# Two transformer blocks: RWKV mixing, gated feed-forward, attention, convolutional feed-forward

A Trainium2 kernel in Tile, and a series of changes to it. Each change is traced through the code, then its result is given.

The kernel carries 256 tokens of width 1024 in two resident tiles `x[0]` and `x[1]` through the stages `ffn1`, `mix`, `ffn2`, attention and convolution. `Stream` brings weights in by DMA, splits the projection weights into a high and a low part, and `mm3` and `mm3x` sum three products in PSUM. `ffn` walks the hidden features group by group, calls `hook` after each group, and in the last group calls `done` for every token tile and half. In `conv_stage`, `prep` finishes the first layer norm of `x[1]` (`attn_stage` has finished that of `x[0]`), `hook` applies its gain and bias to `x[i]` at group 0, and `done` forms the residual sum, the final norm and the store. The order between engines comes from tracked accesses to each tile, and a tile's slot is freed when its last accessor is done.

## The inputs

The reference program's inputs, by name, type and shape:

~~~text
x: float32 [1, 256, 1024]
norm_ffn1: float32 [1, 1024]
ffn1_gate: float32 [1, 1024, 2816]
ffn1_up: float32 [1, 1024, 2816]
ffn1_down: float32 [1, 2816, 1024]
norm_mix: float32 [1, 1024]
w_in: float32 [1, 1024, 3328]
sb_q_norm: float32 [1, 64]
sb_k_norm: float32 [1, 64]
sb_out_norm: float32 [1, 512]
rw_mu: float32 [1, 1792]
rw_w0: float32 [1, 512]
rw_w2: float32 [1, 64, 512]
rw_a0: float32 [1, 512]
rw_a2: float32 [1, 64, 512]
rw_g2: float32 [1, 128, 512]
rw_k_k: float32 [1, 512]
rw_k_a: float32 [1, 512]
rw_r_k: float32 [1, 8, 64]
rw_ln_w: float32 [1, 512]
rw_ln_b: float32 [1, 512]
w_out: float32 [1, 1024, 1024]
norm_ffn2: float32 [1, 1024]
ffn2_gate: float32 [1, 1024, 2816]
ffn2_up: float32 [1, 1024, 2816]
ffn2_down: float32 [1, 2816, 1024]
c_2: float32 [1, 1024]
ctx_2: float32 [1, 256, 1024]
c_ctx_2: float32 [1024]
w_mod_2: float32 [1, 1024, 6144]
b_mod_2: float32 [1, 6144]
w_in_2: float32 [1, 1024, 3584]
b_in_2: float32 [1, 3584]
attn_sink_2: float32 [1, 8]
q_norm_g_2: float32 [1, 64]
k_norm_g_2: float32 [1, 64]
w_branch_a_2: float32 [1, 512, 1024]
w_branch_b_2: float32 [1, 512, 1024]
w_out_2: float32 [1, 1024, 1024]
ln1_g_2: float32 [1, 1024]
ln1_b_2: float32 [1, 1024]
w_up_2: float32 [1, 1024, 5632]
conv_w_2: float32 [1, 3, 5632]
conv_b_2: float32 [1, 5632]
w_down_2: float32 [1, 2816, 1024]
ln2_g_2: float32 [1, 1024]
ln2_b_2: float32 [1, 1024]
~~~

## The kernel

This version passes the check below. Parts that the changes do not touch are left out, as marked.

~~~python
import math
from contextlib import ExitStack
import numpy as np
import concourse.bass as bass
import concourse.tile as tile
from concourse import mybir
F32 = mybir.dt.float32
F32R = mybir.dt.float32r
I32 = mybir.dt.int32
AF = mybir.ActivationFunctionType
ALU = mybir.AluOpType
AX = mybir.AxisListType
D = 1024
DFF = 2816
T = 256
RMS_EPS = 1e-6
HP = 1
PEV = 3
class Env:
    pass
class Stream:
    def __init__(self, e, ahead=3, dma_ahead=6):
        self.e, self.ahead, self.dma_ahead = e, ahead, dma_ahead
        self.src, self.raw, self.parts = [], {}, {}
        self.nd = self.ns = 0
        self.pool = set()
    def add(self, ap, kt, cols, use=None):
        self.src.append((ap, kt, cols, use))
        return len(self.src) - 1
    def stage(self):
        self.pool |= set(range(len(self.src), len(self.src) + NPOOL))
    def load(self, i):
        e, nc = self.e, self.e.nc
        while self.nd < len(self.src) and self.nd <= i + self.dma_ahead:
            ap, kt, cols, _ = self.src[self.nd]
            t = e.wraw.tile([128, kt, cols], F32, tag="raw", name="raw")
            nc.sync.dma_start(t, ap)
            self.raw[self.nd] = t
            self.nd += 1
    def prefetch(self, i):
        e, nc = self.e, self.e.nc
        self.load(i)
        while self.ns < len(self.src) and self.ns <= i + self.ahead:
# ... lines 44 to 49 left out
            hi = e.wsp.tile([128, kt, cols], F32R, tag="whi", name="whi")
            lo = e.wsp.tile([128, kt, cols], F32R, tag="wlo", name="wlo")
            with e.tc.high_priority(HP):
                nc.scalar.copy(hi, raw)
                eng = nc.gpsimd if self.ns in self.pool or self.ns % PEV == 0 else nc.vector
                eng.tensor_tensor(lo, raw, hi.bitcast(F32), op=ALU.subtract)
            self.parts[self.ns] = (hi, lo)
            self.ns += 1
    def get(self, i):
        self.prefetch(i)
        return self.parts.pop(i)
def split_tiles(pool, name, tag=None, bufs=None):
    return [pool.tile([128, 4, T], F32R, tag=tag or f"{name}{h}", name=f"{name}{h}", bufs=bufs) for h in range(2)]
def kblock(w, k0, kt, c0, cols):
    return w[k0 * 128:(k0 + kt) * 128, c0:c0 + cols].rearrange("(k p) f -> p k f", p=128)
def mm3(nc, out, lh, ll, rh, rl, start, stop):
    nc.tensor.matmul(out, lh, rh, start=start, stop=False)
    nc.tensor.matmul(out, lh, rl, start=False, stop=False)
    nc.tensor.matmul(out, ll, rh, start=False, stop=stop)
def rsqrt(e, v, shape, tag, bufs=None):
    nc = e.nc
    if shape[1] == 1:
        vh = e.small.tile(shape, F32, tag=tag + "h", name="rs_h")
        nc.vector.tensor_scalar(vh, v, -0.5, None, op0=ALU.mult)
    s = e.small.tile(shape, I32, tag=tag + "i", name="rs_i", bufs=bufs)
    nc.vector.tensor_scalar(s, v.bitcast(I32), 1, None, op0=ALU.logical_shift_right)
    y = e.small.tile(shape, F32, tag=tag + "y", name="rs_y", bufs=bufs and 2)
    nc.vector.tensor_scalar(y.bitcast(I32), s, -1.0, float(0x5F3759DF), op0=ALU.mult, op1=ALU.add)
    for _ in range(3):
        t = e.small.tile(shape, F32, tag=tag + "t", name="rs_t", bufs=bufs)
        if shape[1] == 1:
            nc.vector.scalar_tensor_tensor(t, y, vh, y, op0=ALU.mult, op1=ALU.mult)
        else:
            nc.vector.tensor_tensor(t, y, y, op=ALU.mult)
            nc.vector.scalar_tensor_tensor(t, t, -0.5, v, op0=ALU.mult, op1=ALU.mult)
        y2 = e.small.tile(shape, F32, tag=tag + "y", name="rs_y", bufs=bufs and 2)
        nc.vector.scalar_tensor_tensor(y2, t, 1.5, y, op0=ALU.add, op1=ALU.mult)
        y = y2
    return y
def split_T(e, src, half, i, dst_h, dst_l, k0=0, ps=None):
    nc = e.nc
    n = src.shape[1] // 128
    if ps is None:
        ps = e.psw.tile([128, n, 128], F32, tag="wk", name="ps_T")
# ... lines 94 to 96 left out
    nc.scalar.copy(dh, ps)
    nc.vector.tensor_tensor(dl, ps, dh.bitcast(F32), op=ALU.subtract)
def stats(e, x):
    return [e.small.tile([128, 2, 6], F32, tag="st", name="st", bufs=4) for _ in x]
def rms_vec(e, x, st, g, t):
    nc = e.nc
    mv = e.small.tile([128, 2], F32, tag="mv", name="mv")
    nc.vector.bn_aggr(mv, st)
    v = e.small.tile([128, 1], F32, tag="v1", name="v1")
    nc.vector.scalar_tensor_tensor(v, mv[:, 0:1], mv[:, 0:1], mv[:, 1:2], op0=ALU.mult, op1=ALU.add)
    nc.vector.tensor_scalar(v, v, RMS_EPS, None, op0=ALU.add)
    r = rsqrt(e, v, [128, 1], "r1")
    for h in range(2):
        sl = slice(h * 512, (h + 1) * 512)
        nc.vector.scalar_tensor_tensor(t[:, sl], x[:, sl], r, g[:, sl], op0=ALU.mult, op1=ALU.mult)
def rms_norm_T(e, x, sts, i, xn, dst_h, dst_l):
    t = e.xn0 if i == 0 else xn()
    if i == 1:
        rms_vec(e, x[i], sts[i], e.g, t)
    for h in range(2):
        split_T(e, t[:, h * 512:(h + 1) * 512], h, i, dst_h, dst_l)
def early_norm(e, x, sts, i):
    if i == 0:
        e.xn0 = e.xp.tile([128, D], F32, tag="xn0", name="xn0")
        rms_vec(e, x[0], sts[0], e.g, e.xn0)
def load_gain(e, row):
    e.g = e.xp.tile([128, D], F32, tag="gB", name="gB")
    e.nc.sync.dma_start(e.g, row.partition_broadcast(128))
FF_W = 256
def ff_blocks(e, wg, wu, wd, c_u=0, extra=lambda m: None):
    s = e.stream
    plan = []
# ... lines 129 to 138 left out
def ffn(e, p, plan, xh, xl, prep, act, done, hook=lambda group: None):
    nc, s = e.nc, e.stream
    y = None
    nj = FF_W // 128
    hs = []
    for gi, (g, u, d) in enumerate(plan):
        hh = p.tile([128, nj, T], F32R, tag="hh", name="hh", bufs=3)
        hl = p.tile([128, nj, T], F32R, tag="hl", name="hl", bufs=3)
        if gi == 0:
            tok = token_first(e, lambda: p.tile([128, FF_W], F32, tag="tok", name="tok"), g, xh, xl, prep)
        ps = [e.psw.tile([128, 2, T], F32, tag="wk", name="ps_gu") for _ in range(nj)]
        for n, bl in enumerate((g, u)):
            if gi == 0 and n == 0:
                continue
            for kb in range(2):
                wh, wl = s.get(bl[kb])
                for k in range(4):
                    for j in range(nj):
                        js = slice(j * 128, (j + 1) * 128)
                        mm3(nc, ps[j][:, n, :], wh[:, k, js], wl[:, k, js],
                            xh[kb][:, k, :], xl[kb][:, k, :], kb + k == 0, kb == 1 and k == 3)
        if gi == 0:
            y = [[e.psa.tile([128, 512], F32, tag="acc", name="y") for _ in range(2)] for _ in range(2)]
            for j in range(nj):
                for i in range(2):
                    nc.tensor.transpose(ps[j][:, 0, i * 128:(i + 1) * 128], tok[i][:, j * 128:(j + 1) * 128], e.ident)
        for j in range(nj):
            act(ps[j], gi * nj + j, hh[:, j, :], hl[:, j, :])
        hs += [(hh[:, j, :], hl[:, j, :]) for j in range(nj)]
        last = gi == len(plan) - 1
        if d:
            if last:
                db = [s.get(b) for b in d]
                order = [(j, i, half) for i in range(2) for half in range(2) for j in range(len(d))]
            else:
                db = [None] * nj
                order = [(j, i, half) for j in range(nj) for i in range(2) for half in range(2)]
            for j, i, half in order:
                if db[j] is None:
                    db[j] = s.get(d[j])
                wh, wl = db[j]
                fs, ts = slice(half * 512, (half + 1) * 512), slice(i * 128, (i + 1) * 128)
                mm3x(nc, y[i][half], hs[j][0][:, ts], hs[j][1][:, ts], wh[:, 0, fs], wl[:, 0, fs],
                     gi == 1 and j == 0, last and j == len(d) - 1)
                if last and j == len(d) - 1:
                    done(i, half, y[i][half])
            hs = hs[nj:]
        hook(gi)
def token_first(e, tmp, g, xh, xl, prep):
    nc = e.nc
    tok, parts = [], []
    for i in range(2):
        prep(i)
        ps = e.psa.tile([128, FF_W], F32, tag="acc", name="ps_tok")
# ... lines 193 to 204 left out
def mm3x(nc, out, xh, xl, wh, wl, start, stop):
    nc.tensor.matmul(out, xh, wh, start=start, stop=False)
    nc.tensor.matmul(out, xh, wl, start=False, stop=False)
    nc.tensor.matmul(out, xl, wh, start=False, stop=stop)
def swiglu_act(e, p):
    nc = e.nc
    def act(ps, j, h_h, h_l):
        sg = p.tile([128, T], F32, tag="sg", name="sg")
        nc.scalar.activation(sg, ps[:, 0, :], AF.Silu)
        h = p.tile([128, T], F32, tag="h", name="h")
        nc.vector.tensor_tensor(h, sg, ps[:, 1, :], op=ALU.mult)
        nc.scalar.copy(h_h, h)
        nc.vector.tensor_tensor(h_l, h, h_h.bitcast(F32), op=ALU.subtract)
    return act
def make_env(ctx, tc):
    e = Env()
    e.tc, e.nc = tc, tc.nc
    e.const = ctx.enter_context(tc.tile_pool(name="const", bufs=1))
    e.small = ctx.enter_context(tc.tile_pool(name="small", bufs=3))
    e.wraw = ctx.enter_context(tc.tile_pool(name="wraw", bufs=WR))
    e.wsp = ctx.enter_context(tc.tile_pool(name="wsp", bufs=WS))
    e.dram = ctx.enter_context(tc.tile_pool(name="dram", bufs=1, space=bass.MemoryType.DRAM))
    e.xp = ctx.enter_context(tc.tile_pool(name="xp", bufs=1))
    e.psa = ctx.enter_context(tc.tile_pool(name="psa", bufs=4, space=bass.MemoryType.PSUM))
    e.psw = ctx.enter_context(tc.tile_pool(name="psw", bufs=4, space=bass.MemoryType.PSUM))
    e.stream = Stream(e)
    return e
def bcast_row(e, pool, row, tag, n=D):
    t = pool.tile([128, n], F32, tag=tag, name=tag)
    e.nc.scalar.dma_start(t, row.partition_broadcast(128))
    return t
def swiglu_stage(e, p, x, sts, plan, hook, early):
# ... lines 237 to 240 left out
    def prep(i):
        rms_norm_T(e, x, st0, i, lambda: p.tile([128, D], F32, tag="xn", name="xn"), xh, xl)
    def done(i, half, y):
        fs = slice(half * 512, (half + 1) * 512)
        nc.vector.scalar_tensor_tensor(x[i][:, fs], y, 0.5, x[i][:, fs], op0=ALU.mult, op1=ALU.add)
        nc.vector.bn_stats(sts[i][:, half, :], x[i][:, fs])
        if early and half == 1:
            early_norm(e, x, sts, i)
    ffn(e, p, plan, xh, xl, prep, swiglu_act(e, p), done, hook)
    return sts
NA = 18
NB = 21
WB = 2
WIDTH = 3
HS_ = 1
SIDE = 0.7
NPOOL = 4
SIDE2 = 0.9
NT2 = 5
WR = 4
WS = 4
NA2 = 16
PAUSE = 2
LATE = 1.0
MOD_V = (0, 1), (3, 4, 2), (5,)
MOD_G = (2, 3, 4, 5, 6, 7), (1, 2, 3, 4, 5, 6, 7, 8), (1, 2, 3, 4, 5, 6)
CONV_AT = 6
NEG_C = -math.exp(-0.5)
VEC_ROWS = [("rw_mu", 14), ("rw_a0", 4), ("rw_k_k", 4), ("rw_k_a", 4), ("rw_r_k", 4)]
# ... lines 270 to 273 left out
    def cols(c):
        return [s.add(kblock(w_in, k, 2, c, 512), 2, 512) for k in (0, 2, 4, 6)]
# ... lines 276 to 295 left out
def proj_feat(e, bl, xh, xl, n, done):
    kt = 8 // len(bl)
    ps = [e.psw.tile([128, T], F32, tag="wk", name="ps_f") for _ in range(n)]
# ... lines 299 to 308 left out
def vec_columns(e, a):
    nc = e.nc
    rows = e.const.tile([32, 128], F32, name="vrows")
# ... lines 312 to 323 left out
    ps = e.psw.tile([128, 32], F32, tag="wk", name="ps_v")
    nc.tensor.transpose(ps, rows, e.ident[0:32, 0:32])
    e.vec = e.const.tile([128, 32], F32, name="vec")
    nc.vector.tensor_copy(e.vec, ps)
    e.omu = e.const.tile([128, 14], F32, name="omu")
    nc.vector.tensor_scalar(e.omu, e.vec[:, 0:14], -1.0, 1.0, op0=ALU.mult, op1=ALU.add)
    e.gqk = e.const.tile([128, 1], F32, name="gqk")
    nc.vector.scalar_tensor_tensor(e.gqk, e.vec[:, V_GQ:V_GQ + 1], 0.125, e.vec[:, V_GK:V_GK + 1],
                                   op0=ALU.mult, op1=ALU.mult)
def mix_consts(e, p, a):
# ... lines 334 to 337 left out
    g2 = p.tile([128, 512], F32, name="g2")
    nc.sync.dma_start(g2, a["rw_g2"][0])
    gain = p.tile([128, 512], F32, name="gain")
# ... lines 341 to 343 left out
    omka = p.tile([128, 4], F32, name="omka")
    nc.vector.tensor_scalar(omka, e.vec[:, V_KA:V_KA + 4], -1.0, 1.0, op0=ALU.mult, op1=ALU.add)
    hrk = p.tile([128, 4, 8], F32, name="hrk")
# ... lines 347 to 350 left out
def mix_stage(e, p, x, sts, a, pl, consts):
# ... lines 352 to 354 left out
    def A(name):
        return p.tile([128, 1024], F32, tag="A", name=name, bufs=NA)
    def B(name, n=4):
        return p.tile([128, n, 512 // n], F32, tag="B", name=name, bufs=NB)
    def big(ap, b):
        return ap.rearrange("p (b n) -> p b n", b=b)
# ... lines 361 to 367 left out
    def prep(i):
        rms_norm_T(e, x, st0, i, lambda: A("xn"), xh, xl)
    tok = token_first(e, lambda: B("tok", 2)[:, 0, :], pl["wag"], xh, xl, prep)
    load_gain(e, a["norm_ffn2"][0])
    def shifted(ps, vc, dst):
        with e.tc.high_priority(HS_):
            nc.scalar.activation(dst, ps, AF.Copy, scale=e.omu[:, vc:vc + 1])
            nc.vector.scalar_tensor_tensor(dst[:, 1:T], ps[:, 0:T - 1], e.vec[:, V_MU + vc:V_MU + vc + 1], dst[:, 1:T],
                                           op0=ALU.mult, op1=ALU.add)
    def rw_cols(key, n, vc, dst):
        run(proj_feat(e, pl[key], xh, xl, n, lambda j, ps: shifted(ps, vc + j, dst[:, j, :])))
    def sb_cols(key):
        pss = [e.psw.tile([128, 512], F32, tag="wk", name="ps_qk") for _ in range(2)]
        yield from proj_tok(e, pl[key], pss, [(xh, xl, 0), (xh, xl, 1)])
        v = e.small.tile([128, 16], F32, tag="v16", name="v16")
# ... lines 383 to 394 left out
    def sb_T(key, qn):
        dst = big(A(key + "T"), 4)
        for i in range(2):
            pt = e.psw.tile([128, 4, 128], F32, tag="wk", name="ps_qkT")
# ... lines 399 to 407 left out
    wag = p.tile([128, 2, T], F32, name="wag")
    for j in range(2):
        pt = e.psw.tile([128, T], F32, tag="wk", name="ps_wag")
# ... lines 411 to 416 left out
    psn = e.psa.tile([128, 2, 8], F32, tag="acc", name="ps_n")
# ... lines 418 to 421 left out
    nv = e.small.tile([128, 16], F32, tag="v16", name="nv")
    nc.vector.tensor_scalar(nv, psn.rearrange("p i h -> p (i h)"), 1e-24, None, op0=ALU.max)
    rt = rsqrt(e, nv, [128, 16], "r16")
    rn = p.tile([8, T], F32, name="rn")
    psr = e.psa.tile([8, T], F32, tag="acc", name="ps_rn")
# ... lines 427 to 429 left out
    tw = p.tile([65, T], F32, name="tw")
# ... lines 431 to 433 left out
    for i in range(2):
        ps = e.psa.tile([128, 512], F32, tag="acc", name="ps_z")
# ... lines 436 to 438 left out
    for m in range(2):
        ps = e.psa.tile([128, 2, T], F32, tag="acc", name="ps_a")
# ... lines 441 to 452 left out
    PP = [A("PP").rearrange("p (c i s t) -> p c i s t", c=2, i=2, s=2) for _ in range(2)]
    PI = big(A("PI"), 4)
    for c in range(4):
        ps = e.psa.tile([128, 2, 2, 128], F32, tag="acc", name="ps_cs")
# ... lines 457 to 460 left out
    PC = p.tile([128, 4, 2, 2], F32, name="PC")
# ... lines 462 to 464 left out
    for m in range(2):
        ps = e.psa.tile([128, 2, T], F32, tag="acc", name="ps_b")
# ... lines 467 to 472 left out
    def ci(t, m):
        return t[:, 2 * m:2 * m + 2].rearrange("p c (i t) -> p (c i) t", i=2)
# ... lines 475 to 488 left out
    bonus = p.tile([128, 2, 8], F32, name="bonus")
    psb = e.psa.tile([128, 2, 8], F32, tag="acc", name="ps_bonus")
# ... lines 491 to 494 left out
    def token_major(src, dst):
        for i in range(2):
            ps = e.psa.tile([128, 4, 128], F32, tag="acc", name="ps_tm")
            for c in range(4):
                nc.tensor.transpose(ps[:, c, :], src(c, i), e.ident)
            dst(i, ps)
    def feat(t):
        return lambda c, i: t[:, c, i * 128:(i + 1) * 128]
    Bt, Kt, Vt = (big(A(n), 2) for n in ("Bt", "Kt", "Vt"))
    XA = [[p.tile([128, 4, 128], F32, tag="B", name="XA", bufs=NB) for _ in range(2)] for _ in range(2)]
    def to(t):
        return lambda i, ps: nc.scalar.copy(t[:, i, :].rearrange("p (c n) -> p c n", c=4), ps)
    def to_xa(i, ps):
        for hg in range(2):
            nc.scalar.copy(XA[i][hg][:, :, 64:128].rearrange("p (c h) n -> p c h n", c=2),
                           ps[:, 2 * hg:2 * hg + 2, :].rearrange("p c (h n) -> p c h n", h=2))
# ... lines 511 to 519 left out
    def out_T(part, k0, k1):
        for i in range(2):
            split_T(e, (osb, yl)[part][:, i, k0 * 128:k1 * 128], 0, i, oh[part:], ol[part:], k0,
                    e.psa.tile([128, k1 - k0, 128], F32, tag="acc", name="ps_oT"))
    pso = []
    def out(part, k0, k1):
        if not pso:
            pso.extend([e.psw.tile([128, 512], F32, tag="wk", name="ps_o") for _ in range(2)] for _ in range(2))
# ... lines 528 to 542 left out
    def out_tiles():
        for l, n in ((oh, "oh"), (ol, "ol")):
            l.append(p.tile([128, 4, T], F32R, tag="A", name=n, bufs=NA))
    def side():
# ... lines 547 to 552 left out
        pss = [e.psw.tile([128, 512], F32, tag="wk", name="ps_v") for _ in range(2)]
# ... lines 554 to 578 left out
def run(steps):
    for _ in steps:
        pass
# ... lines 582 to 590 left out
HOLD = -1
# ... lines 592 to 610 left out
def rwkv_stage(e, p, B, A, big, PP, PC, bt, kt, Bt, Kt, Vt, XA, bonus, wag, g2, lnwb, yl):
    nc, c_ = e.nc, e.cst
    HS = [slice(0, 64), slice(64, 128)]
    def bc(m, n, w=128):
        return m.unsqueeze(1).to_broadcast([128, n, w])
    Rh = big(A("Rh"), 4)
    def states(hg, HB, GT):
        M = None
        for n in range(1, 4):
            pc = PC[:, 2 * hg:2 * hg + 2, (n - 1) // 2, (n - 1) % 2:(n - 1) % 2 + 1].to_broadcast([128, 2, 64])
            if n == 1:
                M = HB[0]
            else:
                ps = e.psa.tile([128, 2, 64], F32, tag="acc", name="ps_M")
# ... lines 625 to 628 left out
                Mn = p.tile([128, 2, 64], F32, tag="M", name="M", bufs=2)
# ... lines 630 to 632 left out
                M = Mn
# ... lines 634 to 636 left out
            for par in range(2):
                ps = e.psa.tile([128, 2, 64], F32, tag="acc", name="ps_y2")
# ... lines 639 to 645 left out
        def h4(t):
            return t.rearrange("p i (h d) -> p i h d", d=64)
        def s4(t):
            return t.unsqueeze(3).to_broadcast([128, 2, 4, 64])
        yv = yl[:, :, hs]
        pg = e.psa.tile([128, 2, 256], F32, tag="acc", name="ps_g2")
# ... lines 652 to 663 left out
        mean = e.small.tile([128, 2, 4], F32, tag="mean", name="mean")
# ... lines 665 to 670 left out
        v = e.small.tile([128, 2, 4], F32, tag="vy", name="vy")
# ... lines 672 to 680 left out
    for hg in range(2):
        HB, GT = {}, {}
# ... lines 683 to 699 left out
def rwkv_unit(e, p, B, bc, HS, hg, i, PPh, PC, bt, kt, Bt, Kt, Vt, XA, yl, Rh, HB, GT):
    nc, c_ = e.nc, e.cst
    RB, U, AB = (B(n) for n in ("RB", "U", "AB"))
    ts = slice(i * 128, (i + 1) * 128)
    c0 = 2 * hg
    def units(t, par):
        return t.rearrange("p (j q) n -> p j q n", q=2)[:, :, par, :]
    for par in range(2):
        ps = e.psa.tile([128, 2, 2, 128], F32, tag="acc", name="ps_m1")
# ... lines 709 to 713 left out
    for par in range(2):
        ps = e.psa.tile([128, 2, 128], F32, tag="acc", name="ps_m3")
# ... lines 716 to 723 left out
    for par in range(2):
        ps = e.psa.tile([128, 2, 2, 128], F32, tag="acc", name="ps_m2")
# ... lines 726 to 730 left out
    def head(t, u):
        return t[:, i, (4 * hg + u) * 64:(4 * hg + u + 1) * 64]
    yv = yl[:, i, hg * 256:(hg + 1) * 256].rearrange("p (h n) -> p h n", h=4)
    for dst, src in ((XA[:, :, 0:64], AK), (yv, RK)):
        ps = e.psa.tile([128, 4, 64], F32, tag="acc", name="ps_x")
# ... lines 736 to 739 left out
    for s in (2, 4, 8, 16, 32):
        nb = 64 // s
        def part(t, o):
            return t.rearrange("p h (b o s) -> p h b o s", o=2, s=s)[:, :, :, o, :]
        Q = B("Q")
        ps = e.psa.tile([128, 4, 128], F32, tag="acc", name="ps_q")
# ... lines 746 to 749 left out
        pu = e.psa.tile([128, 4, nb, s], F32, tag="acc", name="ps_u")
# ... lines 751 to 753 left out
        if s < 32:
            pt = e.psa.tile([128, 4, nb, s], F32, tag="acc", name="ps_t")
# ... lines 756 to 759 left out
    ST = B("ST")
    ps = e.psa.tile([128, 4, 128], F32, tag="acc", name="ps_st")
# ... lines 762 to 765 left out
    ps = e.psa.tile([128, 4, 64], F32, tag="acc", name="ps_y")
# ... lines 767 to 769 left out
    ps = e.psa.tile([128, 2, 128], F32, tag="acc", name="ps_r")
# ... lines 771 to 774 left out
    for half in range(2):
# ... lines 776 to 779 left out
        ps = e.psa.tile([128, 2, 64], F32, tag="acc", name="ps_h")
# ... lines 781 to 784 left out
        HB[n] = p.tile([128, 2, 64], F32, tag=f"HB{n}", name="HB", bufs=2)
        nc.vector.tensor_tensor(HB[n], ps, PC[:, c0:c0 + 2, i, half:half + 1].to_broadcast([128, 2, 64]), op=ALU.mult)
        if n > 0:
            ps = e.psa.tile([128, 2, 64], F32, tag="acc", name="ps_g")
            for u in range(4):
                nc.tensor.matmul(ps[HS[u % 2], u // 2, :], ST[rs, u, 64:128], head(Bt, u)[rs], start=True, stop=True)
            GT[n] = p.tile([128, 2, 64], F32, tag=f"GT{n}", name="GT", bufs=2)
            nc.vector.tensor_tensor(GT[n], ps, bc(c_["id2"], 2, 64), op=ALU.add)
        yield 8
def stick_pair(e, A, B, g0, qT, kT, sv, gain, osb):
    nc, c_ = e.nc, e.cst
    HS = [slice(0, 64), slice(64, 128)]
    gs = (g0, g0 + 1)
    def bc2(m):
        return m.unsqueeze(1).to_broadcast([128, 2, 128])
    L, W = ({g: A(n)[:, 0:768].rearrange("p (b j t) -> p b j t", b=3, j=2) for g in gs} for n in "LW")
    for g in gs:
        for j in range(2):
            hp = HS[j]
            ps = e.psw.tile([128, 3, 128], F32, tag="wk", name="ps_z")
# ... lines 805 to 819 left out
    for g in gs:
        ps = e.psw.tile([128, 2, 2, 128], F32, tag="wk", name="ps_c")
# ... lines 822 to 825 left out
        ps = e.psw.tile([128, 2, 128], F32, tag="wk", name="ps_c2")
# ... lines 827 to 835 left out
    for g in gs:
        ps = e.psw.tile([128, 2, 2, 64], F32, tag="wk", name="ps_o")
# ... lines 838 to 844 left out
    v = e.small.tile([128, 8], F32, tag="v8", name="v8")
# ... lines 846 to 858 left out
ALPHA = 2.0 ** 0.25
class Mod:
    def __init__(self, e, a):
        self.e, self.a = e, a
        self.acc, self.ready = {}, []
        self.rows = e.dram.tile([2, 6, D], F32, name="mod")
    def extra(self, vectors, groups):
        todo = [(r, k) for r in vectors for k in range(8)]
        def go(m):
            if m in groups:
                n, o = len(groups), groups.index(m)
                for r, k in todo[o * len(todo) // n:(o + 1) * len(todo) // n]:
                    self.e.stream.add(kblock(self.a["w_mod_2"][0], k, 1, r * D, D), 1, D,
                                      lambda raw, r=r, k=k: self.step(r, k, raw))
        return go
    def begin(self):
        e, nc, a = self.e, self.e.nc, self.a
        rows = e.const.tile([16, 128], F32, name="crows")
        nc.sync.dma_start(rows[0:8, :], a["c_2"][0].rearrange("(k p) -> k p", p=128))
        nc.sync.dma_start(rows[8:16, :], a["c_ctx_2"].rearrange("(k p) -> k p", p=128))
        self.ones = e.const.tile([128, 32], F32, name="ones")
        nc.gpsimd.memset(self.ones, 1.0)
        yield
        ps = e.psw.tile([128, 16], F32, tag="wk", name="ps_c")
        nc.tensor.transpose(ps, rows, e.ident[0:16, 0:16])
        self.c = e.const.tile([128, 16], F32, name="cc")
        nc.scalar.activation(self.c, ps, AF.Silu)
    def step(self, r, k, raw):
        nc = self.e.nc
        for v in range(2 if r < 2 else 1):
            c = self.c[:, 8 * v + k:8 * v + k + 1]
            if k == 0:
                self.acc[r, v] = self.pool.tile([128, D], F32, tag="macc", name="macc", bufs=4)
# ... lines 892 to 896 left out
    def finish(self, now=False):
        e, nc = self.e, self.e.nc
        for q in self.ready:
            q[1] -= 1
        while self.ready and (now or self.ready[0][1] <= 0):
            r = self.ready.pop(0)[0]
            nv = 2 if r < 2 else 1
            bm = self.pool.tile([128, 512], F32, tag="bm", name="bm", bufs=1)
            nc.gpsimd.memset(bm, 0.0)
            bias = self.a["b_mod_2"][0:1, r * D:(r + 1) * D]
            for q in range(2 * nv):
                nc.gpsimd.dma_start(bm[32 * q:32 * q + 1, :], bias[:, (q % 2) * 512:(q % 2 + 1) * 512])
            ps = e.psw.tile([128, 512], F32, tag="wk", name="ps_mod")
            for q in range(2 * nv):
                nc.tensor.matmul(ps[32 * q:32 * q + 32, :], self.ones, self.acc[r, q // 2][:, (q % 2) * 512:(q % 2 + 1) * 512],
                                 start=True, stop=True)
            n = 64 * nv
            nc.vector.tensor_tensor(bm[0:n], bm[0:n], ps[0:n], op=ALU.add)
            for q in range(2 * nv):
                nc.gpsimd.dma_start(self.rows[q // 2, r:r + 1, (q % 2) * 512:(q % 2 + 1) * 512], bm[32 * q:32 * q + 1, :])
def columns(e, pool, name, rows_src):
    nc = e.nc
    n = sum(v.shape[0] // 128 for v in rows_src)
    rows = pool.tile([n, 128], F32, name=name + "_r", bufs=1)
# ... lines 921 to 926 left out
    ps = e.psw.tile([128, n], F32, tag="wk", name="ps_col")
    nc.tensor.transpose(ps, rows, e.ident[0:n, 0:n])
    out = pool.tile([128, n], F32, name=name, bufs=1)
    nc.vector.tensor_copy(out, ps)
    return out
def affine_T(e, tmp, src, half, i, sc, sh, dst_h, dst_l):
    nc = e.nc
    ps = e.psw.tile([128, 4, 128], F32, tag="wk", name="ps_aT")
# ... lines 935 to 948 left out
    def wide(w, c):
        return [s.add(kblock(w, k, 2, c, 512), 2, 512) for k in (0, 2, 4, 6)]
    def narrow(w, c):
        return [s.add(kblock(w, k, 4, c, 256), 4, 256) for k in (0, 4)]
# ... lines 953 to 958 left out
def ctx_stage(e, p, a):
# ... lines 960 to 962 left out
    for name, parts in (("bkv", [(512, 256), (1280, 256)]), ("bq", [(0, 512), (768, 512)])):
        c_[name] = p.tile([128, 2, parts[0][1]], F32, name=name)
        for n, (o, w) in enumerate(parts):
            nc.sync.dma_start(c_[name][:, n, :], b_in[o:o + w].partition_broadcast(128))
    for name, src, n in (("sink", "attn_sink_2", 8), ("qg", "q_norm_g_2", 64), ("kg", "k_norm_g_2", 64)):
        c_[name] = p.tile([128, n], F32, name=name)
        nc.sync.dma_start(c_[name], a[src][0].partition_broadcast(128))
    c_["ch"], c_["cl"] = split_tiles(p, "ch"), split_tiles(p, "cl")
    def load(i):
        t = p.tile([128, D], F32, tag="ctx", name="ctx", bufs=1)
        nc.sync.dma_start(t, a["ctx_2"][0, i * 128:(i + 1) * 128, :])
        return t
# ... lines 975 to 979 left out
    c_["nsink"] = p.tile([128, 8], F32, name="nsink")
    nc.vector.tensor_scalar(c_["nsink"], c_["sink"], -1.0, None, op0=ALU.mult)
    nc.vector.tensor_scalar(c_["gcol"], c_["gcol"], 0.5, None, op0=ALU.mult)
    for i in range(2):
        for half in range(2):
            affine_T(e, lambda: p.tile([128, 4, 128], F32, tag="cT", name="cT", bufs=1),
# ... lines 986 to 990 left out
def attn_stage(e, p, x, a, pl, c_):
    nc = e.nc
    sink = c_["sink"]
    def A(name):
        return p.tile([128, 1024], F32, tag="A", name=name, bufs=NA2)
    def view(ap, b):
        return ap.rearrange("p (b n) -> p b n", b=b)
    def t512(name):
        return p.tile([128, 512], F32, tag="t512", name=name, bufs=NT2)
    def twide(name):
        return A(name)
# ... lines 1002 to 1004 left out
    def kv_products(src):
        out = []
        for n in range(2):
            ps = e.psa.tile([128, 2, 256], F32, tag="acc", name="ps_kv")
# ... lines 1009 to 1016 left out
    def heads(t):
        return t.rearrange("p (h d) -> p h d", d=64)
    def head_norm(t, n, g):
        sq = twide("sq")[:, 0:n * 64]
        nc.scalar.square(sq, t)
        v = e.small.tile([128, n], F32, tag=f"v{n}", name="v")
# ... lines 1023 to 1038 left out
    def twice(t, n):
        return heads(t).unsqueeze(2).to_broadcast([128, n, 2, 64])
    kh = [p.tile([128, 2, 512], F32R, name=f"kh{n}") for n in range(2)]
    kl = [p.tile([64, 2, 512], F32R, name=f"kl{n}") for n in range(2)]
    V = [p.tile([128, 4, 2, 65], F32, name=f"V{n}") for n in range(2)]
# ... lines 1044 to 1063 left out
    def keys_T(k2, st0):
        for n in range(2):
            pt = e.psw.tile([128, 2, 2, 128], F32, tag="wk", name="ps_kT")
# ... lines 1067 to 1074 left out
    def query_products(n):
        pss = [e.psw.tile([128, 512], F32, tag="wk", name="ps_q2") for _ in range(2)]
        run(proj_tok(e, pl["q"][n], pss, [(*hx, 0), (*hx, 1)]))
        return pss
# ... lines 1079 to 1089 left out
    def queries_T(n, q2):
        qT[n] = [p.tile([128, 8, 128], F32R, tag="A", name=f"qT{n}", bufs=NA2) for _ in range(2)]
        for i in range(2):
            for h2 in range(2):
                pt = e.psw.tile([128, 4, 128], F32, tag="wk", name="ps_qT")
# ... lines 1095 to 1115 left out
    def gate(n):
# ... lines 1117 to 1119 left out
        def act(j, ps):
            f = 2 * n + j
            nc.scalar.activation(g[:, f % 4, :], ps, AF.Tanh, scale=0.5, bias=c_["gcol"][:, f:f + 1])
        yield from proj_feat(e, pl["gate"][n], *hx, 2, act)
    o = [view(A(f"o{n}"), 2) for n in range(2)]
    def scores(n, i, hs, nm, P):
        kv = hs // 4
        ps = e.psa.tile([128, 512], F32, tag="acc", name="ps_s")
# ... lines 1128 to 1130 left out
        if n == 0:
            ms = slice((1 - i) * 128, (2 - i) * 128)
            nc.vector.tensor_tensor(ps[:, ms], ps[:, ms], c_["win"][:, i * 128:(i + 1) * 128], op=ALU.add)
        m = e.small.tile([128, 1], F32, tag="m1", name="m1")
        nc.vector.reduce_max(m, ps, axis=AX.X)
        c = nm[:, hs % 4:hs % 4 + 1]
        if n == 0:
            nc.vector.tensor_scalar(c, m, -0.125, c_["nsink"][:, hs:hs + 1], op0=ALU.mult, op1=ALU.min)
        else:
            nc.vector.tensor_scalar(c, m, -0.125, None, op0=ALU.mult)
        nc.scalar.activation(P, ps, AF.Exp, scale=0.125, bias=c)
    def values(n, hs, P, po):
        pt = e.psa.tile([128, 4, 128], F32, tag="acc", name="ps_pT")
        for st in range(4):
            nc.tensor.transpose(pt[:, st, :], P[:, st * 128:(st + 1) * 128], e.ident)
        PT = p.tile([128, 4, 128], F32, tag="PT", name="PT", bufs=2)
        if hs % 2:
            nc.scalar.copy(PT, pt)
        else:
            nc.vector.tensor_copy(PT, pt)
        yield 2
        for st in range(4):
            nc.tensor.matmul(po, PT[:, st, :], V[n][:, st, hs // 4, :], start=st == 0, stop=st == 3)
    def attention(n):
        for i in range(2):
            prev = None
            for hs in range(9):
                if hs < 8:
                    if hs % 4 == 0:
                        nm = e.small.tile([128, 4], F32, tag="nm", name="nm")
                    P = p.tile([128, 512], F32, tag="P", name="P", bufs=3)
                    scores(n, i, hs, nm, P)
                    yield 2
                if prev is not None:
                    ph, pP, pnm = prev
                    if ph % 4 == 0:
                        po = e.psw.tile([128, 4, 65], F32, tag="wk", name="ps_pv")
                    yield from values(n, ph, pP, po[:, ph % 4, :])
                    yield 4
                    if ph % 4 == 3:
                        den = e.small.tile([128, 4], F32, tag="den", name="den")
                        if n == 0:
                            es = e.small.tile([128, 4], F32, tag="es", name="es")
                            nc.vector.tensor_tensor(es, pnm, sink[:, ph - 3:ph + 1], op=ALU.add)
                            nc.scalar.activation(es, es, AF.Exp)
                            nc.vector.tensor_tensor(den, es, po[:, :, 64], op=ALU.add)
                        else:
                            nc.vector.tensor_copy(den, po[:, :, 64])
                        rd = e.small.tile([128, 4], F32, tag="rd", name="rd")
# ... lines 1180 to 1194 left out
    for n in range(2):
# ... lines 1196 to 1198 left out
        th, tl = ([p.tile([128, 4, T], F32R, tag="A", name=f"oT{n}{q}", bufs=NA2)] for q in "hl")
# ... lines 1200 to 1204 left out
    for n in range(4):
        bl = [e.stream.get(b) for b in pl["branch"][n]]
        for j in range(2):
            f = 2 * n + j
            js = slice(j * 128, (j + 1) * 128)
            ps = e.psw.tile([128, 2, T], F32, tag="wk", name="ps_br")
            for b in range(2):
# ... lines 1212 to 1219 left out
            h, l = mh[f // 4][:, f % 4, :], ml[f // 4][:, f % 4, :]
            nc.scalar.activation(h, t[:, 0, :], AF.Copy, scale=0.5)
            nc.vector.scalar_tensor_tensor(l, t[:, 0, :], 0.5, h.bitcast(F32), op0=ALU.mult, op1=ALU.subtract)
    g1 = A("g1")
    nc.gpsimd.dma_start(g1, e.mod.rows[0, 2].partition_broadcast(128))
    sts = stats(e, x)
    y = [[e.psa.tile([128, 512], F32, tag="acc", name="y2") for _ in range(2)] for _ in range(2)]
    bl = {}
    for k, i, half in ([(k, i, half) for k in range(4) for i in range(2) for half in range(2)]
# ... lines 1229 to 1231 left out
        wh, wl = bl[k]
        ts, fs = slice(i * 128, (i + 1) * 128), slice(half * 512, (half + 1) * 512)
        mm3x(nc, y[i][half], mh[k // 4][:, k % 4, ts], ml[k // 4][:, k % 4, ts], wh[:, 0, fs], wl[:, 0, fs], k == 0, k == 7)
        if k == 7:
            residual(e, t512("gy"), x[i], y[i][half], g1, fs, sts[i], half)
        if k == 7 and i == 0 and half == 1:
            ln_finish(e, x[0], sts[0])
    return sts
def residual(e, t, x, ps, g, fs, st, half):
    nc = e.nc
    nc.vector.tensor_tensor(t, ps, g[:, fs], op=ALU.mult)
    nc.vector.scalar_tensor_tensor(x[:, fs], x[:, fs], ALPHA, t, op0=ALU.mult, op1=ALU.add)
    nc.vector.bn_stats(st[:, half, :], x[:, fs])
def ln_var(e, st):
    nc = e.nc
    mv = e.small.tile([128, 2], F32, tag="mv", name="mv")
    nc.vector.bn_aggr(mv, st)
    v = e.small.tile([128, 1], F32, tag="v1", name="v1")
    nc.vector.tensor_scalar(v, mv[:, 1:2], 1e-5, None, op0=ALU.add)
    return mv[:, 0:1], v
def ln_finish(e, x, st):
    mean, v = ln_var(e, st)
    r = rsqrt(e, v, [128, 1], "r1")
    for h in range(2):
        fs = slice(h * 512, (h + 1) * 512)
        e.nc.vector.tensor_scalar(x[:, fs], x[:, fs], mean, r, op0=ALU.subtract, op1=ALU.mult)
def conv_act(e, p, cw):
    nc = e.nc
    nt = DFF // 128
    def act(ps, j, h_h, h_l):
        u = p.tile([128, 2, T], F32, tag="u", name="u")
        for n in range(2):
            c = [cw[q // 2][:, (q % 2) * 2 * nt + n * nt + j:(q % 2) * 2 * nt + n * nt + j + 1] for q in range(4)]
            nc.scalar.activation(u[:, n, :], ps[:, n, :], AF.Identity, scale=c[1], bias=c[3])
            nc.vector.scalar_tensor_tensor(u[:, n, 1:T], ps[:, n, 0:T - 1], c[0], u[:, n, 1:T], op0=ALU.mult, op1=ALU.add)
            nc.vector.scalar_tensor_tensor(u[:, n, 0:T - 1], ps[:, n, 1:T], c[2], u[:, n, 0:T - 1],
                                           op0=ALU.mult, op1=ALU.add)
        nc.scalar.activation(u[:, 0, :], u[:, 0, :], AF.Silu)
        h = p.tile([128, T], F32, tag="h", name="h")
        nc.vector.tensor_tensor(h, u[:, 0, :], u[:, 1, :], op=ALU.mult)
        nc.scalar.copy(h_h, h)
        nc.vector.tensor_tensor(h_l, h, h_h.bitcast(F32), op=ALU.subtract)
    return act
def conv_consts(e, p, a):
# ... lines 1276 to 1278 left out
    cw1 = yield from columns(e, p, "cw1", [cwv[2], a["conv_b_2"][0]])
    c2 = yield from columns(e, p, "c2", [e.mod.rows[0, 3], e.mod.rows[0, 4], a["ln1_g_2"][0], a["ln1_b_2"][0]])
    sc = p.tile([128, 8], F32, name="sc2")
    sh = p.tile([128, 8], F32, name="sh2")
# ... lines 1283 to 1287 left out
def conv_stage(e, p, x, a, plan, sts, out, consts):
# ... lines 1289 to 1291 left out
    xh, xl = split_tiles(p, "xh", bufs=1), split_tiles(p, "xl", bufs=1)
    st0 = sts
    def prep(i):
        if i == 1:
            ln_finish(e, x[i], st0[i])
        for half in range(2):
            affine_T(e, lambda: p.tile([128, 4, 128], F32, tag="hT", name="hT"), x[i][:, half * 512:(half + 1) * 512],
                     half, i, sc, sh, xh, xl)
    e.mod.pool = p
    rows = {}
    for name, src in (("ln1_g", a["ln1_g_2"][0]), ("ln1_b", a["ln1_b_2"][0]), ("ln2_g", a["ln2_g_2"][0]),
                      ("ln2_b", a["ln2_b_2"][0])):
        rows[name] = p.tile([128, D], F32, name=name, bufs=1)
        nc.sync.dma_start(rows[name], src.partition_broadcast(128))
    sums = [e.small.tile([128, 2], F32, tag=f"sums{i}", name="sums") for i in range(2)]
    def hook(group):
        e.mod.finish()
        if group == 8:
            rows["g2"] = p.tile([128, D], F32, name="g2", bufs=1)
            nc.sync.dma_start(rows["g2"], e.mod.rows[0, 5].partition_broadcast(128))
        if group == 0:
            for name in ("ln1_g", "ln1_b"):
                nc.scalar.activation(rows[name], rows[name], AF.Copy, scale=ALPHA)
            for i in range(2):
                nc.gpsimd.tensor_tensor(x[i], x[i], rows["ln1_g"], op=ALU.mult)
                nc.gpsimd.tensor_tensor(x[i], x[i], rows["ln1_b"], op=ALU.add)
    def done(i, half, y):
        fs = slice(half * 512, (half + 1) * 512)
        t = p.tile([128, 512], F32, tag="gy", name="gy")
        nc.vector.tensor_tensor(t, y, rows["g2"][:, fs], op=ALU.mult)
        nc.vector.scalar_tensor_tensor(x[i][:, fs], t, 1.0, x[i][:, fs], op0=ALU.mult, op1=ALU.add,
                                       accum_out=sums[i][:, half:half + 1])
        if half == 1:
            m = e.small.tile([128, 2], F32, tag="mean2", name="mean2")
            nc.vector.tensor_scalar(m[:, 0:1], sums[i][:, 0:1], sums[i][:, 1:2], -1.0 / D, op0=ALU.add, op1=ALU.mult)
            sq = p.tile([128, D], F32, tag="sq", name="sq", bufs=1)
            nc.scalar.activation(sq, x[i], AF.Square, bias=m[:, 0:1], accum_out=m[:, 1:2])
            for h in range(2):
                hs = slice(h * 512, (h + 1) * 512)
                nc.vector.scalar_tensor_tensor(x[i][:, hs], x[i][:, hs], m[:, 0:1], rows["ln2_g"][:, hs],
                                               op0=ALU.add, op1=ALU.mult)
            v = e.small.tile([128, 1], F32, tag="v1", name="v1")
            nc.vector.tensor_scalar(v, m[:, 1:2], 1.0 / D, 1e-5, op0=ALU.mult, op1=ALU.add)
            r = rsqrt(e, v, [128, 1], "r1")
            for h in range(2):
                hs = slice(h * 512, (h + 1) * 512)
                if i == 0:
                    nc.scalar.activation(x[i][:, hs], x[i][:, hs], AF.Copy, scale=r)
                    nc.gpsimd.tensor_tensor(x[i][:, hs], x[i][:, hs], rows["ln2_b"][:, hs], op=ALU.add)
                else:
                    nc.vector.scalar_tensor_tensor(x[i][:, hs], x[i][:, hs], r, rows["ln2_b"][:, hs],
                                                   op0=ALU.mult, op1=ALU.add)
                nc.sync.dma_start(out[0, i * 128:(i + 1) * 128, hs], x[i][:, hs])
    ffn(e, p, plan, xh, xl, prep, conv_act(e, p, cw), done, hook)
def pack(c):
    off, where, parts = 0, {}, []
    for k, v in c.items():
        v = v.astype(np.float32)
        where[k] = (off, v.shape[1])
        off += v.shape[1]
        parts.append(v)
    return np.ascontiguousarray(np.concatenate(parts, 1)), where
# ... lines 1354 to 1388 left out
_FIRST = ["x", "norm_ffn1", "ffn1_gate", "ffn1_up", "ffn1_down", "norm_mix", "w_in", "sb_q_norm", "sb_k_norm",
          "sb_out_norm", "rw_mu", "rw_w0", "rw_w2", "rw_a0", "rw_a2", "rw_g2", "rw_k_k", "rw_k_a", "rw_r_k", "rw_ln_w",
          "rw_ln_b", "w_out", "norm_ffn2", "ffn2_gate", "ffn2_up", "ffn2_down"]
_SECOND = ["c", "ctx", "c_ctx", "w_mod", "b_mod", "w_in", "b_in", "attn_sink", "q_norm_g", "k_norm_g", "w_branch_a",
           "w_branch_b", "w_out", "ln1_g", "ln1_b", "w_up", "conv_w", "conv_b", "w_down", "ln2_g", "ln2_b"]
_INS = _FIRST + [n + "_2" for n in _SECOND]
_OUT = (1, T, D)
STAGES = ("ffn1", "mix", "ffn2", "second")
def selectors():
    return (np.arange(512)[None, :] // 64 == np.arange(8)[:, None]).astype(np.float32)
def load_consts(e, pool, name, src, where):
    t = pool.tile([128, src.shape[1]], F32, name=name)
    e.nc.sync.dma_start(t, src)
    return {k: t[:, o:o + w] for k, (o, w) in where.items()}
def build(tc, a, out, stages=STAGES):
    nc = tc.nc
    with ExitStack() as ctx:
        e = make_env(ctx, tc)
        x = []
        for i in range(2):
            t = e.xp.tile([128, D], F32, tag=f"x{i}", name=f"x{i}")
            nc.sync.dma_start(t, a["x"][0, i * 128:(i + 1) * 128, :])
            x.append(t)
        e.ident = e.const.tile([128, 128], F32, name="ident")
        nc.scalar.dma_start(e.ident, a["ident"])
        pl = {}
        e.mod = Mod(e, a) if "second" in stages else None
        for s in stages:
            if s == "mix":
                pl[s] = mix_blocks(e, a["w_in"][0], a["w_out"][0])
            elif s == "second":
                pl[s] = attn_blocks(e, a["w_in_2"][0], a["w_branch_a_2"][0], a["w_branch_b_2"][0], a["w_out_2"][0])
                pl["conv"] = ff_blocks(e, a["w_up_2"][0], a["w_up_2"][0], a["w_down_2"][0], DFF,
                                       e.mod.extra(MOD_V[2], MOD_G[2]))
            else:
                part = int(s == "ffn2")
                pl[s] = ff_blocks(e, a[s + "_gate"][0], a[s + "_up"][0], a[s + "_down"][0],
                                  extra=e.mod.extra(MOD_V[part], MOD_G[part]) if e.mod else lambda m: None)
        sts = stats(e, x)
        for i in range(2):
            for h in range(2):
                nc.vector.bn_stats(sts[i][:, h, :], x[i][:, h * 512:(h + 1) * 512])
        if stages[0] != "second":
            load_gain(e, a["norm_" + stages[0]][0])
            early_norm(e, x, sts, 0)
        class Steps:
            def __init__(self, gen, at):
                self.gen, self.at, self.result, self.open = gen, at, None, True
            def step(self):
                try:
                    next(self.gen)
                except StopIteration as r:
                    self.result, self.open = r.value, False
            def hook(self, group):
                if self.open and group >= self.at:
                    self.step()
            def __call__(self):
                while self.open:
                    self.step()
                return self.result
        def ffn_stage(name, *steps):
            def hook(group):
                for t in steps:
                    t.hook(group)
                if mod:
                    mod.finish(group == DFF // FF_W - 1)
            with tc.tile_pool(name=name, bufs=2) as p:
                if mod:
                    mod.pool = p
                return swiglu_stage(e, p, x, sts, pl[name], hook, name == "ffn1")
        mod = e.mod
        with tc.tile_pool(name="mixc", bufs=1) as pm:
            consts = Steps(mix_consts(e, pm, a), 2)
            sts = ffn_stage("ffn1", *([Steps(mod.begin(), 0)] if mod else []), consts,
                            Steps((load_gain(e, a["norm_mix"][0]) for _ in range(1)), 2))
            with tc.tile_pool(name="mix", bufs=1) as p:
                sts = mix_stage(e, p, x, sts, a, pl["mix"], consts())
        with tc.tile_pool(name="convc", bufs=1) as pv:
            conv = Steps(conv_consts(e, pv, a), CONV_AT)
            with tc.tile_pool(name="ctx", bufs=1) as pc:
                ctx_ = Steps(ctx_stage(e, pc, a), 1)
                sts = ffn_stage("ffn2", *([ctx_, conv] if mod else []))
                if mod:
                    with tc.tile_pool(name="attn", bufs=1) as p:
                        sts = attn_stage(e, p, x, a, pl["second"], ctx_())
            if mod:
                with tc.tile_pool(name="conv", bufs=2) as p:
# ... lines 1476 to 1479 left out
def kernel(**inputs):
# ... lines 1481 to 1490 left out
    for key, value in arrays.items():
        args[key[3:-5]] = nc.dram_tensor(key, value.shape, mybir.dt.from_np(value.dtype), kind="ExternalInput").ap()
    out = nc.dram_tensor("out_0_dram", _OUT, F32, kind="ExternalOutput").ap()
# ... lines 1494 to 1498 left out
~~~

## The check

Each version is built for the chip and then run in the instruction-level simulator with its race detector on. The run must end, and the outputs must be finite and agree with the reference within bounds. A version can fail by a data race (a PSUM bank conflict among them), a semaphore race, a deadlock, NaN or inf, wrong values, a read of memory that it has not written, or a refusal by the build. The simulator fills memory that was never written with NaN and refuses most reads of bytes that still belong to an earlier tile. Tile gives a tile its slot at its first write; tiles of one tag take their slots in the order in which the code first writes them, while other ready work may be reordered; a deadlock over slots is found when the kernel is built.

## Change 1, to the kernel above

~~~diff
--- before.py
+++ after.py
@@ -1242,19 +1242,16 @@
     nc.vector.tensor_tensor(t, ps, g[:, fs], op=ALU.mult)
     nc.vector.scalar_tensor_tensor(x[:, fs], x[:, fs], ALPHA, t, op0=ALU.mult, op1=ALU.add)
     nc.vector.bn_stats(st[:, half, :], x[:, fs])
-def ln_var(e, st):
+def ln_finish(e, x, st):
     nc = e.nc
     mv = e.small.tile([128, 2], F32, tag="mv", name="mv")
     nc.vector.bn_aggr(mv, st)
     v = e.small.tile([128, 1], F32, tag="v1", name="v1")
     nc.vector.tensor_scalar(v, mv[:, 1:2], 1e-5, None, op0=ALU.add)
-    return mv[:, 0:1], v
-def ln_finish(e, x, st):
-    mean, v = ln_var(e, st)
     r = rsqrt(e, v, [128, 1], "r1")
     for h in range(2):
         fs = slice(h * 512, (h + 1) * 512)
-        e.nc.vector.tensor_scalar(x[:, fs], x[:, fs], mean, r, op0=ALU.subtract, op1=ALU.mult)
+        nc.vector.tensor_scalar(x[:, fs], x[:, fs], mv[:, 0:1], r, op0=ALU.subtract, op1=ALU.mult)
 def conv_act(e, p, cw):
     nc = e.nc
     nt = DFF // 128
@@ -1303,7 +1300,7 @@
                       ("ln2_b", a["ln2_b_2"][0])):
         rows[name] = p.tile([128, D], F32, name=name, bufs=1)
         nc.sync.dma_start(rows[name], src.partition_broadcast(128))
-    sums = [e.small.tile([128, 2], F32, tag=f"sums{i}", name="sums") for i in range(2)]
+    sts = stats(e, x)
     def hook(group):
         e.mod.finish()
         if group == 8:
@@ -1317,30 +1314,13 @@
                 nc.gpsimd.tensor_tensor(x[i], x[i], rows["ln1_b"], op=ALU.add)
     def done(i, half, y):
         fs = slice(half * 512, (half + 1) * 512)
-        t = p.tile([128, 512], F32, tag="gy", name="gy")
-        nc.vector.tensor_tensor(t, y, rows["g2"][:, fs], op=ALU.mult)
-        nc.vector.scalar_tensor_tensor(x[i][:, fs], t, 1.0, x[i][:, fs], op0=ALU.mult, op1=ALU.add,
-                                       accum_out=sums[i][:, half:half + 1])
+        residual(e, p.tile([128, 512], F32, tag="gy", name="gy"), x[i], y, rows["g2"], fs, sts[i], half)
         if half == 1:
-            m = e.small.tile([128, 2], F32, tag="mean2", name="mean2")
-            nc.vector.tensor_scalar(m[:, 0:1], sums[i][:, 0:1], sums[i][:, 1:2], -1.0 / D, op0=ALU.add, op1=ALU.mult)
-            sq = p.tile([128, D], F32, tag="sq", name="sq", bufs=1)
-            nc.scalar.activation(sq, x[i], AF.Square, bias=m[:, 0:1], accum_out=m[:, 1:2])
+            ln_finish(e, x[i], sts[i])
             for h in range(2):
                 hs = slice(h * 512, (h + 1) * 512)
-                nc.vector.scalar_tensor_tensor(x[i][:, hs], x[i][:, hs], m[:, 0:1], rows["ln2_g"][:, hs],
-                                               op0=ALU.add, op1=ALU.mult)
-            v = e.small.tile([128, 1], F32, tag="v1", name="v1")
-            nc.vector.tensor_scalar(v, m[:, 1:2], 1.0 / D, 1e-5, op0=ALU.mult, op1=ALU.add)
-            r = rsqrt(e, v, [128, 1], "r1")
-            for h in range(2):
-                hs = slice(h * 512, (h + 1) * 512)
-                if i == 0:
-                    nc.scalar.activation(x[i][:, hs], x[i][:, hs], AF.Copy, scale=r)
-                    nc.gpsimd.tensor_tensor(x[i][:, hs], x[i][:, hs], rows["ln2_b"][:, hs], op=ALU.add)
-                else:
-                    nc.vector.scalar_tensor_tensor(x[i][:, hs], x[i][:, hs], r, rows["ln2_b"][:, hs],
-                                                   op0=ALU.mult, op1=ALU.add)
+                nc.vector.tensor_tensor(x[i][:, hs], x[i][:, hs], rows["ln2_g"][:, hs], op=ALU.mult)
+                nc.vector.tensor_tensor(x[i][:, hs], x[i][:, hs], rows["ln2_b"][:, hs], op=ALU.add)
                 nc.sync.dma_start(out[0, i * 128:(i + 1) * 128, hs], x[i][:, hs])
     ffn(e, p, plan, xh, xl, prep, conv_act(e, p, cw), done, hook)
 def pack(c):
~~~

The final layer norm of `conv_stage` now goes through `residual`, `bn_stats` and `ln_finish`, with gain and bias applied on the vector engine, in place of the `sums`, `Square` and per-half code. Two things are to be checked: whether the tiles of the rebound `sts` stay distinct from those `prep` reads through `st0`, and whether `x[i]` carries exactly one factor of `ALPHA` into the residual sum.

`st0 = sts` runs before `sts = stats(e, x)`, so `prep` keeps the incoming pair and `done` sees a new pair. The tag `st` has `bufs=4` and each `stats` call names two tiles. `prep(1)` reads `st0[1]` inside `token_first` at group 0, while the new pair is first written by `bn_stats` in `residual`, which `done` reaches only when `last` is true. Two pairs fit in four slots, so the tiles stay distinct.

After the first norm, `x[i]` holds a plain normalised value n. At group 0 `hook` still runs `nc.scalar.activation(rows[name], rows[name], AF.Copy, scale=ALPHA)` on `ln1_g` and `ln1_b`, and then forms `x[i]` = ALPHA·(n·g + b) = ALPHA·h.

`done` used to add this with the scalar `1.0`. It now calls `residual`, whose second vector instruction multiplies `x[:, fs]` by `ALPHA` again. The sum is ALPHA²·h + t, a weight of 2^0.5 = 1.414 on h where 2^0.25 = 1.189 belongs. `ln_finish` removes only the mean and a common scale, so the wrong ratio of h to t reaches the output.

Verdict: it gives wrong values.

Result: the version gave wrong values.

~~~text
output 0 (1, 256, 1024): relative error 2.006e-02 (under 2e-2 is asked for); farthest at (0, 223, 434): -1.416299819946289 for -1.617889642715454
~~~

## Change 2, to the kernel above

~~~diff
--- before.py
+++ after.py
@@ -15,6 +15,7 @@
 T = 256
 RMS_EPS = 1e-6
 HP = 1
+ENDS = lambda nc: (nc.vector, nc.gpsimd, nc.vector, nc.vector)
 PEV = 3
 class Env:
     pass
@@ -1242,16 +1243,15 @@
     nc.vector.tensor_tensor(t, ps, g[:, fs], op=ALU.mult)
     nc.vector.scalar_tensor_tensor(x[:, fs], x[:, fs], ALPHA, t, op0=ALU.mult, op1=ALU.add)
     nc.vector.bn_stats(st[:, half, :], x[:, fs])
-def ln_var(e, st):
+def ln_stats(e, st):
     nc = e.nc
     mv = e.small.tile([128, 2], F32, tag="mv", name="mv")
     nc.vector.bn_aggr(mv, st)
     v = e.small.tile([128, 1], F32, tag="v1", name="v1")
     nc.vector.tensor_scalar(v, mv[:, 1:2], 1e-5, None, op0=ALU.add)
-    return mv[:, 0:1], v
+    return mv[:, 0:1], rsqrt(e, v, [128, 1], "r1")
 def ln_finish(e, x, st):
-    mean, v = ln_var(e, st)
-    r = rsqrt(e, v, [128, 1], "r1")
+    mean, r = ln_stats(e, st)
     for h in range(2):
         fs = slice(h * 512, (h + 1) * 512)
         e.nc.vector.tensor_scalar(x[:, fs], x[:, fs], mean, r, op0=ALU.subtract, op1=ALU.mult)
@@ -1303,45 +1303,30 @@
                       ("ln2_b", a["ln2_b_2"][0])):
         rows[name] = p.tile([128, D], F32, name=name, bufs=1)
         nc.sync.dma_start(rows[name], src.partition_broadcast(128))
-    sums = [e.small.tile([128, 2], F32, tag=f"sums{i}", name="sums") for i in range(2)]
+    sts = stats(e, x)
     def hook(group):
         e.mod.finish()
         if group == 8:
             rows["g2"] = p.tile([128, D], F32, name="g2", bufs=1)
             nc.sync.dma_start(rows["g2"], e.mod.rows[0, 5].partition_broadcast(128))
         if group == 0:
-            for name in ("ln1_g", "ln1_b"):
-                nc.scalar.activation(rows[name], rows[name], AF.Copy, scale=ALPHA)
             for i in range(2):
                 nc.gpsimd.tensor_tensor(x[i], x[i], rows["ln1_g"], op=ALU.mult)
                 nc.gpsimd.tensor_tensor(x[i], x[i], rows["ln1_b"], op=ALU.add)
     def done(i, half, y):
         fs = slice(half * 512, (half + 1) * 512)
-        t = p.tile([128, 512], F32, tag="gy", name="gy")
-        nc.vector.tensor_tensor(t, y, rows["g2"][:, fs], op=ALU.mult)
-        nc.vector.scalar_tensor_tensor(x[i][:, fs], t, 1.0, x[i][:, fs], op0=ALU.mult, op1=ALU.add,
-                                       accum_out=sums[i][:, half:half + 1])
+        residual(e, p.tile([128, 512], F32, tag="gy", name="gy"), x[i], y, rows["g2"], fs, sts[i], half)
         if half == 1:
-            m = e.small.tile([128, 2], F32, tag="mean2", name="mean2")
-            nc.vector.tensor_scalar(m[:, 0:1], sums[i][:, 0:1], sums[i][:, 1:2], -1.0 / D, op0=ALU.add, op1=ALU.mult)
-            sq = p.tile([128, D], F32, tag="sq", name="sq", bufs=1)
-            nc.scalar.activation(sq, x[i], AF.Square, bias=m[:, 0:1], accum_out=m[:, 1:2])
-            for h in range(2):
-                hs = slice(h * 512, (h + 1) * 512)
-                nc.vector.scalar_tensor_tensor(x[i][:, hs], x[i][:, hs], m[:, 0:1], rows["ln2_g"][:, hs],
-                                               op0=ALU.add, op1=ALU.mult)
-            v = e.small.tile([128, 1], F32, tag="v1", name="v1")
-            nc.vector.tensor_scalar(v, m[:, 1:2], 1.0 / D, 1e-5, op0=ALU.mult, op1=ALU.add)
-            r = rsqrt(e, v, [128, 1], "r1")
-            for h in range(2):
-                hs = slice(h * 512, (h + 1) * 512)
-                if i == 0:
-                    nc.scalar.activation(x[i][:, hs], x[i][:, hs], AF.Copy, scale=r)
-                    nc.gpsimd.tensor_tensor(x[i][:, hs], x[i][:, hs], rows["ln2_b"][:, hs], op=ALU.add)
-                else:
-                    nc.vector.scalar_tensor_tensor(x[i][:, hs], x[i][:, hs], r, rows["ln2_b"][:, hs],
-                                                   op0=ALU.mult, op1=ALU.add)
-                nc.sync.dma_start(out[0, i * 128:(i + 1) * 128, hs], x[i][:, hs])
+            mean, r = ln_stats(e, sts[i])
+            nb = e.small.tile([128, 1], F32, tag="nb", name="nb")
+            nc.vector.scalar_tensor_tensor(nb, mean, -1.0, r, op0=ALU.mult, op1=ALU.mult)
+            engs = (nc.gpsimd, nc.gpsimd, nc.gpsimd, nc.gpsimd) if i == 0 else ENDS(nc)
+            for c, eng in enumerate(engs):
+                cs = slice(c * D // len(engs), (c + 1) * D // len(engs))
+                nc.scalar.activation(x[i][:, cs], x[i][:, cs], AF.Identity, scale=r, bias=nb)
+                eng.tensor_tensor(x[i][:, cs], x[i][:, cs], rows["ln2_g"][:, cs], op=ALU.mult)
+                eng.tensor_tensor(x[i][:, cs], x[i][:, cs], rows["ln2_b"][:, cs], op=ALU.add)
+                nc.sync.dma_start(out[0, i * 128:(i + 1) * 128, cs], x[i][:, cs])
     ffn(e, p, plan, xh, xl, prep, conv_act(e, p, cw), done, hook)
 def pack(c):
     off, where, parts = 0, {}, []
~~~

The end of `conv_stage` is rewritten around `residual` and `ln_stats`, with normalisation on the scalar engine by quarters, gain and bias on engines chosen per quarter, and the `ALPHA` scaling of `ln1_g` and `ln1_b` removed. Two things are to be checked: whether `ALPHA` still reaches `x[i]` exactly once, and whether `r` and `nb` together give `(x - mean) * r` on every quarter before its store.

At group 0 `hook` now multiplies `x[i]` by `ln1_g` and adds `ln1_b` as they were loaded, so `x[i]` holds h = n·g + b with no factor. In `done`, `residual` computes `x[:, fs]` times `ALPHA` plus `t`, once for each half of each `x[i]`. The sum is ALPHA·h + t, the same as the earlier scaled rows with the scalar `1.0`, so the factor enters once.

`ln_stats` returns `mean` and the `rsqrt` result `r`; `nb` is mean·(−1)·r. The Trainium skill, "ScalarE: Activation LUTs", gives an ACTIVATE as `func(scale * in + bias)` with per-partition operands allowed, so `Identity` yields r·x − mean·r = (x − mean)·r. The quarters are 0–255, 256–511, 512–767 and 768–1023, which cover `D` exactly.

On each quarter the activation, multiply, add and store touch the same bytes of `x[i]`, so tracked accesses order them even when `eng` is `nc.gpsimd`, whose operands are all in SBUF. `r` holds one of three `r1y` slots until its five readers, `nb` and the four activations, finish, and none of them waits for the next token tile.

Verdict: it passes the check.

Result: the version passed the check.

## Change 3, to the kernel above

~~~diff
--- before.py
+++ after.py
@@ -1242,16 +1242,15 @@
     nc.vector.tensor_tensor(t, ps, g[:, fs], op=ALU.mult)
     nc.vector.scalar_tensor_tensor(x[:, fs], x[:, fs], ALPHA, t, op0=ALU.mult, op1=ALU.add)
     nc.vector.bn_stats(st[:, half, :], x[:, fs])
-def ln_var(e, st):
+def ln_stats(e, st):
     nc = e.nc
     mv = e.small.tile([128, 2], F32, tag="mv", name="mv")
     nc.vector.bn_aggr(mv, st)
     v = e.small.tile([128, 1], F32, tag="v1", name="v1")
     nc.vector.tensor_scalar(v, mv[:, 1:2], 1e-5, None, op0=ALU.add)
-    return mv[:, 0:1], v
+    return mv[:, 0:1], rsqrt(e, v, [128, 1], "r1")
 def ln_finish(e, x, st):
-    mean, v = ln_var(e, st)
-    r = rsqrt(e, v, [128, 1], "r1")
+    mean, r = ln_stats(e, st)
     for h in range(2):
         fs = slice(h * 512, (h + 1) * 512)
         e.nc.vector.tensor_scalar(x[:, fs], x[:, fs], mean, r, op0=ALU.subtract, op1=ALU.mult)
@@ -1310,8 +1309,6 @@
             rows["g2"] = p.tile([128, D], F32, name="g2", bufs=1)
             nc.sync.dma_start(rows["g2"], e.mod.rows[0, 5].partition_broadcast(128))
         if group == 0:
-            for name in ("ln1_g", "ln1_b"):
-                nc.scalar.activation(rows[name], rows[name], AF.Copy, scale=ALPHA)
             for i in range(2):
                 nc.gpsimd.tensor_tensor(x[i], x[i], rows["ln1_g"], op=ALU.mult)
                 nc.gpsimd.tensor_tensor(x[i], x[i], rows["ln1_b"], op=ALU.add)
~~~

`ln_var` becomes `ln_stats`, which also returns the `rsqrt` result, and the group 0 `hook` no longer scales `ln1_g` and `ln1_b` by `ALPHA`. Two things are to be checked: whether `ln_finish` receives the same `mean` and `r` as before with no caller of `ln_var` left, and whether the `x[i]` that `done` adds to `t` still carries the factor `ALPHA`.

`ln_stats` keeps the bodies of the old lines: `bn_aggr` into `mv`, `v` = variance + 1e-5, and then `rsqrt(e, v, [128, 1], "r1")` with the same shape and tag. `ln_finish` unpacks `mean, r = ln_stats(e, st)` and issues the same instructions in the same order. The printed use of `ln_var` was that one call, so the rename changes no value.

At group 0 `hook` now forms `x[i]` = n·`ln1_g` + `ln1_b` = h from rows as loaded. `done` in this version is untouched: it adds `t` through `nc.vector.scalar_tensor_tensor(x[i][:, fs], t, 1.0, x[i][:, fs], op0=ALU.mult, op1=ALU.add,`, so both terms enter with weight 1.

`ALPHA` remains in `residual`, which `attn_stage` calls before the first norm; `ln_finish` then subtracts the mean and divides by the deviation, so that factor does not remain as a scale on h. The final sum is h + t in place of 1.189·h + t, with `ALPHA` = 2^0.25. The norm in `done` cannot restore a changed ratio, so the stored values are wrong.

Verdict: it gives wrong values.

Result: the version gave wrong values.

~~~text
output 0 (1, 256, 1024): relative error 2.371e-02 (under 2e-2 is asked for); farthest at (0, 223, 434): -1.8546100854873657 for -1.617889642715454
~~~

## Change 4, on top of change 2

~~~diff
--- before.py
+++ after.py
@@ -1303,7 +1303,7 @@
                       ("ln2_b", a["ln2_b_2"][0])):
         rows[name] = p.tile([128, D], F32, name=name, bufs=1)
         nc.sync.dma_start(rows[name], src.partition_broadcast(128))
-    sts = stats(e, x)
+    sums = [e.small.tile([128, 2], F32, tag=f"sums{i}", name="sums") for i in range(2)]
     def hook(group):
         e.mod.finish()
         if group == 8:
~~~

In `conv_stage` the fresh `stats` tiles are replaced by a `sums` list, so `sts` in `done` refers to the function's parameter. Two things are to be checked: whether the incoming `sts` tiles still hold their slots and have had their last `st0` read before `residual` writes them again, and whether the `sums` tiles can stand without any write or read in the rest of the function.

`st0 = sts` stands before this line, and `sts` is no longer rebound, so both names are the parameter's two tiles. `prep(1)` reads `st0[1]` through `ln_finish`, and `token_first` calls it at group 0; the other tile, `sts[0]`, was read by `ln_finish` in `attn_stage`. `done` writes `sts[i][:, half, :]` through `residual` only in the last group. The write to the same bytes is tracked after those reads, and a slot is freed only after the tile's last accessor, which is now the `bn_aggr` in `done`. The tiles therefore still own their slots.

For each `i`, `done` comes with `half` 0 and then 1, and the two `bn_stats` overwrite both halves of the `[128, 2, 6]` tile. `ln_stats` runs after the second, so it aggregates only the new statistics.

From the `sums` line to the final `ffn` call every line is printed, and none reads or writes `sums`. A tile takes its slot at its first write, so these two tiles never take one, nothing waits for their release, and no unwritten byte is read. The norm in `done` keeps the values of the version it starts from.

Verdict: it passes the check.

Result: the version passed the check.
